# A change to a kernel

A Trainium2 kernel in Tile. Each change is traced through the code before it is run; then its result is given, and at the end why.

## The inputs

From the reference program:

~~~python
D_MODEL = 1024
BATCH = 1
SEQ = 512
DEPTH = 2
ATT_HEAD_DIM = 64
ATT_WIDTH = D_MODEL // 2
ATT_HEADS = ATT_WIDTH // ATT_HEAD_DIM
Q_BLOCK = 128
LRU_WIDTH = D_MODEL
LRU_BLOCK_DIM = 64
LRU_BLOCKS = LRU_WIDTH // LRU_BLOCK_DIM
LRU_CONV = 4
LRU_C = 8.0
RWKV_HEAD_DIM = 64
RWKV_WIDTH = D_MODEL // 2
RWKV_HEADS = RWKV_WIDTH // RWKV_HEAD_DIM
DECAY_LORA = 64
AAA_LORA = 64
GATE_LORA = 128
RWKV_GN_EPS = 64e-5
D_FF = ((8 * D_MODEL // 3 + 127) // 128) * 128
N_BRANCH = 3
N_SUB = 3
N_ADA = 3 * N_SUB
LN_EPS = 1e-5
DEEPNORM_ALPHA = (2 * DEPTH) ** 0.25
DEEPNORM_BETA = (8 * DEPTH) ** -0.25
ATT_COLS = 3 * ATT_WIDTH + ATT_HEADS
LRU_COLS = 2 * LRU_WIDTH
RWKV_COLS = 3 * RWKV_WIDTH + DECAY_LORA + AAA_LORA + GATE_LORA
GATE_COLS = N_BRANCH * D_MODEL
D_IN = ATT_COLS + LRU_COLS + RWKV_COLS + GATE_COLS
kernel_name = "hybrid_fox_rglru_rwkv7_macaron_deepnorm"
~~~

The reference program's inputs, by name, type and shape:

~~~text
x: float32 [1, 512, 1024]
c: float32 [1, 1024]
ada_w: float32 [2, 1024, 9216]
ada_b: float32 [2, 9216]
ln_g: float32 [2, 3, 1024]
ln_b: float32 [2, 3, 1024]
ffn_up: float32 [2, 2, 1024, 5632]
ffn_down: float32 [2, 2, 2816, 1024]
w_in: float32 [2, 1024, 8456]
fox_f_bias: float32 [2, 8]
lru_conv_w: float32 [2, 4, 1024]
lru_conv_b: float32 [2, 1024]
lru_ga_w: float32 [2, 16, 64, 64]
lru_ga_b: float32 [2, 1024]
lru_gx_w: float32 [2, 16, 64, 64]
lru_gx_b: float32 [2, 1024]
lru_lambda: float32 [2, 1024]
rwkv_mu: float32 [2, 1792]
rwkv_w0: float32 [2, 512]
rwkv_w2: float32 [2, 64, 512]
rwkv_a0: float32 [2, 512]
rwkv_a2: float32 [2, 64, 512]
rwkv_g2: float32 [2, 128, 512]
rwkv_k_k: float32 [2, 512]
rwkv_k_a: float32 [2, 512]
rwkv_r_k: float32 [2, 8, 64]
rwkv_gn_w: float32 [2, 512]
rwkv_gn_b: float32 [2, 512]
w_proj_a: float32 [2, 512, 1024]
w_proj_b: float32 [2, 1024, 1024]
w_proj_c: float32 [2, 512, 1024]
w_out: float32 [2, 1024, 1024]
~~~

## The kernel

This version passes the check below. Parts that the changes do not touch are left out, as marked.

~~~python
import math
from contextlib import ExitStack
import concourse.bass as bass
import concourse.tile as tile
from concourse import mybir
from concourse._compat import with_exitstack
from concourse.masks import make_identity
F32 = mybir.dt.float32
F32R = mybir.dt.float32r
AF = mybir.ActivationFunctionType
ALU = mybir.AluOpType
PSUM = bass.MemoryType.PSUM
P = 128
S = 512
D = 1024
DFF = 2816
NT = S // P
KB = D // P
ALPHA = 4 ** 0.25
LN_EPS = 1e-5
U8 = mybir.dt.uint8
I32 = mybir.dt.int32
H = 8
DH = 64
NC = S // 64
WBASE = {"raw": 3, "hi": 4}
WEXT = {"raw": 0, "hi": 5}
BANKS = {"g": 2, "s": 3, "r": 2, "c": 1}
WIDE = {"g": "ggrr", "s": "sssc"}
CHUNKS = (4, 4, 4, 5, 5)
GELU = math.sqrt(2 / math.pi)
EXPC = math.exp(-0.5)
GN_EPS = 64e-5
LRU_C = 8.0
GATED = 8
GBUF = 2
O_ATT, O_LRU, O_RWKV, O_GATE = 0, 1544, 3592, 5384
VECS = [("lru_conv_w", 32), ("lru_conv_b", 8), ("lru_ga_b", 8), ("lru_gx_b", 8), ("lru_lambda", 8),
        ("rwkv_mu", 14), ("rwkv_w0", 4), ("rwkv_a0", 4), ("rwkv_k_k", 4), ("rwkv_k_a", 4), ("rwkv_r_k", 4),
        ("rwkv_gn_w", 4), ("rwkv_gn_b", 4)]
HALVES = (("lru_ga_b", 8), ("lru_gx_b", 8), ("rwkv_w0", 4), ("rwkv_a0", 4))
class Trunk:
    def __init__(self, ctx, tc, a, out):
        self.tc, self.nc, self.a, self.out = tc, tc.nc, a, out
        self.bg = []
        self.n = 0
        self.on_pool = False
        self.wmode, self.wcount = "all", {"raw": -1, "hi": -1}
        self.cp = ctx.enter_context(tc.tile_pool(name="const", bufs=1))
        self.wp = ctx.enter_context(tc.tile_pool(name="weights", bufs=1))
        self.sp = ctx.enter_context(tc.tile_pool(name="small", bufs=3))
        self.pp = ctx.enter_context(tc.tile_pool(name="psum", bufs=1, space=PSUM))
        self.wide, self.turn = True, {"g": -1, "s": -1}
        self.dp = ctx.enter_context(tc.tile_pool(name="spill", bufs=1, space=bass.MemoryType.DRAM))
        self.xs = self.dp.tile([S, D], F32, name="xspill")
        self.gd = self.dp.tile([max(GATED, 1), P, S], F32, name="gspill")
        nc, cp = self.nc, self.cp
        self.hhi = cp.tile([P, KB, S], F32R, name="hhi")
        self.hlo = cp.tile([P, KB, S], F32R, name="hlo")
        self.ident = cp.tile([P, P], F32, name="ident")
        make_identity(nc, self.ident)
        self.ones = cp.tile([P, P], F32, name="ones")
        nc.vector.memset(self.ones, 1.0)
        self.mhalf = cp.tile([P, 8], F32, name="mhalf")
        nc.vector.memset(self.mhalf, -0.5)
    def masks(self):
        nc, cp = self.nc, self.cp
        with self.tc.tile_pool(name="mk", bufs=1) as mp:
            s = mp.tile([P, 64], I32, name="mk_s")
            t = mp.tile([P, 64], I32, name="mk_t")
            x = mp.tile([P, 64], I32, name="mk_x")
            e = mp.tile([P, 64], I32, name="mk_e")
            f = mp.tile([P, 64], I32, name="mk_f")
            nc.gpsimd.iota(s, pattern=[[0, 64]], base=0, channel_multiplier=1)
            nc.gpsimd.iota(t, pattern=[[1, 64]], base=0, channel_multiplier=0)
            nc.vector.tensor_scalar(out=s, in0=s, scalar1=63, scalar2=None, op0=ALU.bitwise_and)
            nc.vector.tensor_tensor(out=x, in0=s, in1=t, op=ALU.bitwise_xor)
            self.mq = cp.tile([P, 6, 64], U8, name="mq")
            self.mt = cp.tile([P, 6, 64], U8, name="mt")
            for l in range(6):
                nc.vector.tensor_scalar(out=e, in0=x, scalar1=l, scalar2=None, op0=ALU.arith_shift_right)
                nc.vector.tensor_scalar(out=e, in0=e, scalar1=1, scalar2=None, op0=ALU.is_equal)
                for pos, m in ((t, self.mq), (s, self.mt)):
                    nc.vector.tensor_scalar(out=f, in0=pos, scalar1=l, scalar2=1, op0=ALU.arith_shift_right,
                                            op1=ALU.bitwise_and)
                    nc.vector.tensor_tensor(out=f, in0=f, in1=e, op=ALU.bitwise_and)
                    nc.vector.tensor_copy(m[:, l, :], f)
            nc.vector.tensor_tensor(out=e, in0=t, in1=s, op=ALU.is_gt)
            nc.vector.tensor_tensor(out=f, in0=t, in1=s, op=ALU.is_ge)
            self.amask = cp.tile([P, 2, P], F32, name="amask")
            for par in range(2):
                r0, a0 = (0, 64) if par == 0 else (64, 0)
                nc.vector.tensor_copy(self.amask[:, par, r0 : r0 + 64], f)
                nc.vector.tensor_copy(self.amask[:, par, a0 : a0 + 64], e)
        self.id64 = cp.tile([P, 64], F32, name="id64")
        nc.vector.tensor_copy(self.id64[0:64], self.ident[0:64, 0:64])
        nc.vector.tensor_copy(self.id64[64:P], self.ident[64:P, 64:P])
        self.hones = cp.tile([P, P], F32, name="hones")
        nc.vector.memset(self.hones, 0.0)
        nc.vector.memset(self.hones[0:64, 0:64], 1.0)
        nc.vector.memset(self.hones[64:P, 64:P], 1.0)
        self.causal = cp.tile([P, P], F32, name="causal")
        nc.vector.memset(self.causal, 0.0)
        nc.gpsimd.affine_select(out=self.causal, in_=self.causal, pattern=[[-1, P]], compare_op=ALU.is_ge,
                                fill=-1e30, base=0, channel_multiplier=1)
    def nm(self, s):
        self.n += 1
        return f"{s}_{self.n}"
    def ps(self, tag):
        if self.wide:
            self.turn[tag] = i = (self.turn[tag] + 1) % 4
            tag = WIDE[tag][i]
        return self.pp.tile([P, 512], F32, tag=tag, bufs=BANKS[tag], name=self.nm("p" + tag))
    def open_res(self):
        self.res = ExitStack()
        self.lp = self.res.enter_context(self.tc.tile_pool(name=self.nm("res"), bufs=1, reuse_waits="tile"))
        self.xt = self.lp.tile([P, NT, D], F32, name=self.nm("xt"))
        self.gb = self.lp.tile([P, D], F32, name=self.nm("gb"))
        self.lng = self.lp.tile([P, D], F32, name=self.nm("lng"))
        self.lnb = self.lp.tile([P, D], F32, name=self.nm("lnb"))
    def slot(self, kind):
        nb, ne = WBASE[kind], WEXT[kind]
        if self.wmode == "base" or not ne:
            return self.wp, nb
        if self.wmode == "ext":
            return self.we, ne
        i = self.wcount[kind] = (self.wcount[kind] + 1) % (nb + ne)
        return (self.wp, nb) if i < nb else (self.we, ne)
    def open_we(self):
        self.wes = ExitStack()
        self.we = self.wes.enter_context(self.tc.tile_pool(name=self.nm("we"), bufs=1, reuse_waits="tile"))
        self.ap = self.we
    def raw(self, *aps):
        pool, n = self.slot("raw")
        t = pool.tile([P, 2048], F32, tag="raw", bufs=n, name=self.nm("raw"))
        views, o = [], 0
        for ap in aps:
            k, c = ap.shape[1], ap.shape[2]
            v = t[:, o : o + k * c].rearrange("p (k c) -> p k c", k=k)
            self.nc.sync.dma_start(out=v, in_=ap)
            views.append(v)
            o += k * c
        return views
    def split_w(self, v, pool=None, bufs=None):
        k, c = v.shape[1], v.shape[2]
        if pool is None:
            pool, bufs = self.slot("hi")
        hi = pool.tile([P, k, c], F32R, tag="hi", bufs=bufs, name=self.nm("hi"))
        lo = pool.tile([P, k, c], F32R, tag="lo", bufs=bufs, name=self.nm("lo"))
        self.nc.scalar.activation(hi, v, AF.Copy)
        eng = self.nc.gpsimd if self.on_pool else self.nc.vector
        eng.tensor_tensor(out=lo, in0=v, in1=hi.bitcast(F32), op=ALU.subtract)
        return hi, lo
    def mm3(self, ps, lhi, llo, rhi, rlo, start, stop):
        mm = self.nc.tensor.matmul
        mm(out=ps, lhsT=lhi, rhs=rhi, start=start, stop=False)
        mm(out=ps, lhsT=lhi, rhs=rlo, start=False, stop=False)
        mm(out=ps, lhsT=llo, rhs=rhi, start=False, stop=stop)
    def bg_step(self, n=1):
        for _ in range(n):
            while self.bg:
                try:
                    next(self.bg[0])
                    break
                except StopIteration:
                    self.bg.pop(0)
            if not self.bg:
                return
    def bg_drain(self):
        while self.bg:
            self.bg_step()
    def load_c(self):
        nc = self.nc
        c8 = self.lp.tile([P, D], F32, tag="tmp", bufs=1, name="c8")[0:KB, 0:P]
        nc.sync.dma_start(out=c8, in_=self.a["c"].rearrange("o (k p) -> (o k) p", p=P))
        ps = self.ps("s")
        nc.tensor.transpose(ps[:, 0:KB], c8, self.ident[0:KB, 0:KB])
        self.cact = self.cp.tile([P, KB], F32, name="cact")
        nc.scalar.activation(self.cact, ps[:, 0:KB], AF.Silu)
    def ada_start(self, l, v, acc):
        self.nc.gpsimd.memset(acc, 0.0)
        self.nc.sync.dma_start(out=acc[0:1, :], in_=self.a["ada_b"][l : l + 1, v * D : (v + 1) * D])
        return acc
    def ada(self, l, v, dst, add, mul, acc=None):
        nc = self.nc
        w = self.a["ada_w"][l, :, v * D : (v + 1) * D].rearrange("(k p) f -> p k f", p=P)
        acc = self.ada_start(l, v, self.ap.tile([P, D], F32, tag="acc", bufs=1, name=self.nm("acc"))) if acc is None else acc
        for kk in range(KB // 2):
            (r,) = self.raw(w[:, 2 * kk : 2 * kk + 2, :])
            for i in range(2):
                k = 2 * kk + i
                nc.vector.scalar_tensor_tensor(out=acc, in0=r[:, i, :], scalar=self.cact[:, k : k + 1], in1=acc,
                                               op0=ALU.mult, op1=ALU.add)
            yield
        ps = self.ps("s")
# ... lines 196 to 200 left out
    def spread(self, g):
        for h in range(2):
            ps = self.ps("s")
            for i in range(4):
                k = 4 * h + i
                self.nc.tensor.matmul(out=ps[:, i * P : (i + 1) * P], lhsT=g[:, k : k + 1].to_broadcast([P, P]),
                                      rhs=self.ident, start=True, stop=True)
            self.nc.vector.tensor_copy(self.gb[:, h * 512 : (h + 1) * 512], ps)
    def col(self, name):
        return self.cp.tile([P, KB], F32, tag=name, bufs=2, name=self.nm(name))
    def rstd(self, ssum, n, eps):
        w = ssum.shape[1]
        v = self.sp.tile([P, w], F32, tag=f"var{w}", bufs=3 if w == 1 else 2, name=self.nm("var"))
        self.nc.vector.tensor_scalar(out=v, in0=ssum, scalar1=1.0 / n, scalar2=eps, op0=ALU.mult, op1=ALU.add)
        r = self.sp.tile([P, w], F32, tag=f"rstd{w}", bufs=3 if w == 1 else 2, name=self.nm("rstd"))
        self.nc.gpsimd.tensor_tensor(out=r, in0=v, in1=self.mhalf[:, 0:w], op=ALU.pow)
        return r
    def stats(self, x, s):
        nc = self.nc
        nm = self.sp.tile([P, 1], F32, tag="nm", name=self.nm("nm"))
        nc.vector.tensor_scalar(out=nm, in0=s, scalar1=-1.0 / D, scalar2=None, op0=ALU.mult)
        junk = self.lp.tile([P, D], F32, tag="xn", bufs=2, name=self.nm("junk"))
        ss = self.sp.tile([P, 1], F32, tag="ss", name=self.nm("ss"))
        nc.scalar.activation(junk, x, AF.Square, bias=nm, accum_out=ss)
        return nm, self.rstd(ss, D, LN_EPS)
    def modulate(self, t, s, sub):
        self.affine(t, self.turned(self.normed(t, s), "s"), *self.mods[sub])
    def normed(self, t, s):
        nc = self.nc
        x = self.xt[:, t, :]
        nm, r = self.stats(x, s)
        nr = self.sp.tile([P, 1], F32, tag="nr", name=self.nm("nr"))
        nc.vector.tensor_tensor(out=nr, in0=nm, in1=r, op=ALU.mult)
        xn = self.lp.tile([P, D], F32, tag="xn", bufs=2, name=self.nm("xn"))
        nc.scalar.activation(xn, x, AF.Identity, bias=nr, scale=r)
        return xn
    def turned(self, xn, tag):
        pss = [self.ps(tag), self.ps(tag)]
        for k in range(KB):
            self.nc.tensor.transpose(pss[k // 4][:, k % 4 * P : (k % 4 + 1) * P], xn[:, k * P : (k + 1) * P], self.ident)
        return pss
    def affine(self, t, pss, sc1, sh, g):
        nc = self.nc
        hf = self.lp.tile([P, KB, P], F32, tag="hf", bufs=1, name=self.nm("hf"))
# ... lines 245 to 255 left out
    def load_ln(self, l, s):
        nc = self.nc
        nc.sync.dma_start(out=self.lng, in_=self.a["ln_g"][l, s : s + 1, :].broadcast_to([P, D]))
        nc.sync.dma_start(out=self.lnb, in_=self.a["ln_b"][l, s : s + 1, :].broadcast_to([P, D]))
    def finish(self, t, pss, nxt, add_alpha):
        nc = self.nc
        x = self.xt[:, t, :]
        tmp = self.lp.tile([P, D], F32, tag="tmp", bufs=1, name=self.nm("tmp"))
        s2 = self.sp.tile([P, 2], F32, tag="s2", name=self.nm("s2"))
# ... lines 265 to 269 left out
        s = self.sp.tile([P, 1], F32, tag="s", name=self.nm("s"))
# ... lines 271 to 273 left out
        s = self.sp.tile([P, 1], F32, tag="s", name=self.nm("s"))
# ... lines 275 to 282 left out
    def token_major(self, acc, lhs, rhs, first, last, kbs, by_tile, then=None):
        todo = [(t, k) for t in range(NT) for k in kbs] if by_tile else [(t, k) for k in kbs for t in range(NT)]
        for t, k in todo:
            tk = slice(t * P, (t + 1) * P)
            (ahi, alo), (whi, wlo) = lhs(k), rhs(k)
            for h in range(2):
                c = slice(h * 512, (h + 1) * 512)
                self.mm3(acc[t][h], ahi[:, tk], alo[:, tk], whi[:, 0, c], wlo[:, 0, c], k == first, k == last)
            if by_tile and k == last and t:
                then(t - 1)
        if by_tile:
            then(NT - 1)
    def accumulators(self, early):
        tags = [early] * 2 + ["g" if early == "s" else "s"] * 2
        return [[self.ps(tag), self.ps(tag)] for tag in tags]
    def ffn(self, l, f, sub, nxt, begin):
        nc = self.nc
        up = self.a["ffn_up"][l, f].rearrange("(k p) f -> p k f", p=P)
        down = self.a["ffn_down"][l, f].rearrange("(k p) f -> p k f", p=P)
        with self.tc.tile_pool(name=self.nm("ffn"), bufs=1, reuse_waits="tile") as fp:
            def up_load(b, n):
                u, g = (up[:, :, o + b * P : o + (b + n) * P] for o in (0, DFF))
                if n == 2:
                    (u,), (g,) = self.raw(u), self.raw(g)
                else:
                    u, g = self.raw(u, g)
                return [[r[:, :, i * P : (i + 1) * P] for r in (u, g)] for i in range(n)]
            def up_mm(pss, ws, a, b):
                for ps, w in zip(pss, ws):
                    self.gemm_part(ps, w, a, b)
            def up_act(pss, hi, lo):
                su = fp.tile([P, S], F32, tag="su", bufs=2, name=self.nm("su"))
                nc.scalar.activation(su, pss[0], AF.Silu)
                nc.vector.tensor_tensor(out=su, in0=pss[1], in1=su, op=ALU.mult)
                self.split_act(su, hi, lo)
            b0 = 0
            for c, n in enumerate(CHUNKS):
# ... lines 320 to 323 left out
                ahi = fp.tile([P, n, S], F32R, tag="ahi", name=self.nm("ahi"))
                alo = fp.tile([P, n, S], F32R, tag="alo", name=self.nm("alo"))
# ... lines 326 to 358 left out
                for j in range(0, n, 2):
                    m = min(2, n - j)
                    (r,) = self.raw(down[:, b0 + j : b0 + j + m, :])
                    for i in range(m):
                        if last and j + i == WEXT["hi"]:
# ... lines 364 to 367 left out
                def evict(t):
                    x = self.xt[:, t, :]
                    tmp = self.lp.tile([P, D], F32, tag="tmp", bufs=1, name=self.nm("tmp"))
                    for h in range(2):
                        cc = slice(h * 512, (h + 1) * 512)
                        nc.vector.tensor_tensor(out=tmp[:, cc], in0=acc[t][h], in1=self.gb[:, cc], op=ALU.mult)
                        nc.vector.scalar_tensor_tensor(out=x[:, cc], in0=x[:, cc], scalar=ALPHA if c == 0 else 1.0,
                                                       in1=tmp[:, cc], op0=ALU.mult, op1=ALU.add)
# ... lines 376 to 380 left out
    def load_vecs(self, l):
        nc, cp = self.nc, self.cp
        rows = sum(n for _, n in VECS)
        vcol = cp.tile([P, rows], F32, tag="vcol", bufs=2, name=self.nm("vcol"))
        self.voff = {}
        t = self.lp.tile([P, D], F32, tag="tmp", bufs=1, name=self.nm("vrow"))[0:rows, 0:P]
# ... lines 387 to 401 left out
        omu = cp.tile([P, 14], F32, tag="omu", bufs=2, name=self.nm("omu"))
        oka = cp.tile([P, 4], F32, tag="oka", bufs=2, name=self.nm("oka"))
# ... lines 404 to 406 left out
        half = cp.tile([P, 24], F32, tag="vhalf", bufs=2, name=self.nm("vhalf"))
# ... lines 408 to 414 left out
    def vec(self, name, i, n=1):
        o = self.voff[name] + i
        return self.vcol[:, o : o + n]
    def tanh_half(self, out, src, name, i):
        o = sum(n for k, n in HALVES[: [k for k, _ in HALVES].index(name)]) + i
        self.nc.scalar.activation(out, src, AF.Tanh, bias=self.vhalf[:, o : o + 1], scale=0.5)
    def softplus_neg(self, y, pool, tag):
        nc = self.nc
        shape = list(y.shape)
        T = lambda n: pool.tile(shape, F32, tag=tag + n, name=self.nm(tag + n))
# ... lines 425 to 437 left out
        nc.vector.tensor_tensor(out=p, in0=p, in1=e, op=ALU.add)
        return p
    def gemm_fm(self, w, ps):
        self.gemm_part(ps, self.split_w(w), 0, S)
    def gemm_part(self, ps, ws, a, b):
        hi, lo = ws
        for k in range(KB):
            self.mm3(ps[:, a:b], hi[:, k, :], lo[:, k, :], self.hhi[:, k, a:b], self.hlo[:, k, a:b], k == 0, k == KB - 1)
    def shift(self, ps, i, dst):
        nc = self.nc
        nc.scalar.activation(dst, ps, AF.Copy, scale=self.omu[:, i : i + 1])
        nc.vector.scalar_tensor_tensor(out=dst[:, 1:S], in0=ps[:, 0 : S - 1], scalar=self.vec("rwkv_mu", i),
                                       in1=dst[:, 1:S], op0=ALU.mult, op1=ALU.add)
    def split_act(self, src, hi, lo):
        self.nc.scalar.activation(hi, src, AF.Copy)
        self.nc.vector.tensor_tensor(out=lo, in0=src, in1=hi.bitcast(F32), op=ALU.subtract)
    def rwkv_pair(self, l, p, rp):
        nc = self.nc
        V = lambda name: self.vec("rwkv_" + name, p)
        Z = lambda n: rp.tile([P, S], F32, tag="z", bufs=7, name=self.nm(n))
        T1 = lambda n, shape: rp.tile(shape, F32, tag=n, bufs=1, name=self.nm(n))
# ... lines 459 to 461 left out
        w2a2, g2 = T1("w2a2", [P, P]), T1("g2", [P, P])
# ... lines 463 to 472 left out
        L = Z("L")
# ... lines 474 to 481 left out
        Pp = T1("Pp", [P, NC, 65])
# ... lines 483 to 493 left out
        rn = self.sp.tile([P, 8], F32, tag="rn", bufs=2, name=self.nm("rn"))
# ... lines 495 to 504 left out
        AR = T1("AR", [P, NT, 4, 64])
# ... lines 506 to 515 left out
        pc = self.sp.tile([P, NC], F32, tag="pc", bufs=2, name=self.nm("pc"))
# ... lines 517 to 532 left out
        UV = T1("UV", [P, NC, P])
# ... lines 534 to 540 left out
        KT = T1("KT", [P, NC, P])
# ... lines 542 to 552 left out
        AM = T1("AM", [P, 2, NC, P])
# ... lines 554 to 568 left out
        Q = T1("Q", [P, 8, 64])
        T, Y = (Z(n).rearrange("p (u c) -> p u c", u=8) for n in "TY")
        for m in (Q, T):
            nc.gpsimd.tensor_copy(m, self.id64.unsqueeze(1).to_broadcast([P, 8, 64]))
        HV = ((slice(0, 64), 1, 0), (slice(64, P), 0, 64))
        def xt(half, u):
            r, par, c0 = HV[half]
            return AM[r, u // 4, 2 * (u % 4) + par, c0 : c0 + 64]
        def rounds(lhs, rhs, w=64, o=0):
            ps = [self.ps("r"), self.ps("r")]
            rows = [slice(64 * half + o, 64 * half + o + w) for half in range(2)]
            for u in range(8):
                for half in range(2):
                    mm(out=ps[half][rows[half], u * w : (u + 1) * w], lhsT=lhs(half, u), rhs=rhs(half, u), start=True, stop=True)
            return [ps[half][rows[half], 0 : 8 * w].rearrange("p (u c) -> p u c", u=8) for half in range(2)]
        def pred(dst, mask, src):
            for half in range(2):
                r = HV[half][0]
                nc.vector.copy_predicated(dst[r], mask[r].unsqueeze(1).to_broadcast([64, 8, 64]), src[half])
        of = lambda m: (lambda half, u: m[HV[half][0], u, :])
# ... lines 589 to 619 left out
        S0, SP, UX = T1("S0", [P, P]), T1("SP", [P, P]), T1("UX", [P, P])
# ... lines 621 to 634 left out
            nc.vector.tensor_copy(UX[ru], px[ru])
            if c < NC - 1:
                ts(out=SP, in0=S0, scalar1=pc[:, c : c + 1], scalar2=None, op0=ALU.mult)
            for hh in range(2):
                mm(out=pu[ru, hh * 64 : hh * 64 + 64], lhsT=Q[ru, 4 * hh + t, :], rhs=UX[ru, hh * 64 : hh * 64 + 64],
                   start=True, stop=True)
            act(UV[ru, c, :], pu[ru], AF.Copy)
            for hh in range(2):
                mm(out=px[rv, hh * 64 : hh * 64 + 64], lhsT=AM[:, hh, c, cr : cr + 64],
                   rhs=UV[:, c, hh * 64 : hh * 64 + 64], start=False, stop=True, skip_group_check=True)
            if c < NC - 1:
                for hh in range(2):
                    r = slice(64 * hh, 64 * hh + 64)
                    mm(out=pst[r], lhsT=KT[:, c, hh * 64 : hh * 64 + 64], rhs=UV[:, c, hh * 64 : hh * 64 + 64],
                       start=True, stop=True)
                for hh in range(2):
                    r = slice(64 * hh, 64 * hh + 64)
                    stt(out=S0[r, r], in0=pst[r], scalar=pc[r, c : c + 1], in1=SP[r, r], op0=ALU.mult, op1=ALU.add)
            nc.vector.tensor_copy(Yt[rv, t, :], px[rv])
            yield
        y3 = Yt.rearrange("p t (h v) -> p (t h) v", h=2)
        sm = self.sp.tile([P, 8], F32, tag="gsum", bufs=2, name=self.nm("gsum"))
        nc.vector.tensor_reduce(out=sm, in_=y3, op=ALU.add, axis=mybir.AxisListType.X)
        ts(out=sm, in0=sm, scalar1=-1.0 / DH, scalar2=None, op0=ALU.mult)
        bc = lambda v: v.unsqueeze(2).to_broadcast([P, 8, DH])
        tt(out=y3, in0=y3, in1=bc(sm), op=ALU.add)
        yq = Z("yq")
        act(yq, Yt.rearrange("p t c -> p (t c)"), AF.Square)
        sv = self.sp.tile([P, 8], F32, tag="gvar", bufs=2, name=self.nm("gvar"))
        nc.vector.tensor_reduce(out=sv, in_=yq.rearrange("p (g v) -> p g v", v=DH), op=ALU.add, axis=mybir.AxisListType.X)
        rg = self.rstd(sv, DH, GN_EPS)
        tt(out=y3, in0=y3, in1=bc(rg), op=ALU.mult)
        yield
        py = self.ps("r")
        for t in range(NT):
            nc.tensor.transpose(py[:, t * P : (t + 1) * P], Yt[:, t, :], self.ident)
        o = Z("o")
        act(o, py, AF.Identity, bias=V("gn_b"), scale=V("gn_w"))
        tt(out=o, in0=o, in1=bv, op=ALU.add)
        pg = self.ps("r")
        mm(out=pg, lhsT=g2, rhs=self.sgl, start=True, stop=True)
        tt(out=self.rout[:, p, :], in0=o, in1=pg, op=ALU.mult)
        yield
    def fox_prelude(self, l, ap):
        nc = self.nc
        (w,) = self.raw(self.w_in[:, :, 1536:1544])
        hi, lo = self.split_w(w)
        fb = ap.tile([P, H], F32, tag="fbias", name=self.nm("fbias"))
        nc.scalar.dma_start(out=fb, in_=self.a["fox_f_bias"][l : l + 1, :].broadcast_to([P, H]))
        ps = self.ps("s")
        for k in range(KB):
            self.mm3(ps[0:H, :], hi[:, k, :], lo[:, k, :], self.hhi[:, k, :], self.hlo[:, k, :], k == 0, k == KB - 1)
        yf = ap.tile([P, S], F32, tag="e", bufs=2, name=self.nm("yf"))[0:H, :]
        nc.vector.tensor_copy(yf, ps[0:H, :])
        ps = self.ps("s")
        for t in range(NT):
            nc.tensor.transpose(ps[:, t * H : (t + 1) * H], yf[:, t * P : (t + 1) * P], self.ident[0:H, 0:H])
        y = ap.tile([P, NT, H], F32, tag="fy", name=self.nm("fy"))
        nc.vector.tensor_tensor(out=y, in0=ps[:, 0 : NT * H].rearrange("p (t h) -> p t h", t=NT),
                                in1=fb.unsqueeze(1).to_broadcast([P, NT, H]), op=ALU.add)
        sp = self.softplus_neg(y, ap, "fsp")
        ps = self.ps("s")
        for t in range(NT):
            nc.tensor.transpose(ps[0:H, t * P : (t + 1) * P], sp[:, t, :], self.ident)
        nF = ap.tile([P, S], F32, tag="e", bufs=2, name=self.nm("nF"))[0:H, :]
        ones = self.ones[0:H, 0:1].to_broadcast([H, S])
        nc.vector.tensor_tensor_scan(out=nF, data0=ones, data1=ps[0:H, :], initial=0.0, op0=ALU.mult, op1=ALU.add)
        nc.vector.tensor_scalar(out=nF, in0=nF, scalar1=8.0, scalar2=None, op0=ALU.mult)
        self.nF = self.dp.tile([H, S], F32, tag="nF", bufs=2, name=self.nm("nFd"))
        nc.sync.dma_start(out=self.nF, in_=nF)
    def fox_pair(self, l, p, ap):
        nc = self.nc
        mm = nc.tensor.matmul
        qs = ap.tile([P, S], F32, tag="q", bufs=1, name=self.nm("q"))
        ks = ap.tile([P, S], F32, tag="k", bufs=1, name=self.nm("k"))
        vs = ap.tile([P, NT, P], F32, tag="v", bufs=1, name=self.nm("v"))
        nc.scalar.activation(qs, self.gemm("aq", p), AF.Copy)
        yield 5.2
        nc.vector.tensor_copy(ks, self.gemm("ak", p))
        yield 5.2
        vf = ap.tile([P, S], F32, tag="e", bufs=2, name=self.nm("vf"))
        nc.vector.tensor_copy(vf, self.gemm("av", p))
        pv = self.ps("s")
        for t in range(NT):
            nc.tensor.transpose(pv[:, t * P : (t + 1) * P], vf[:, t * P : (t + 1) * P], self.ident)
        nc.scalar.activation(vs.rearrange("p t c -> p (t c)"), pv, AF.Copy)
        yield 5.2
        ot = ap.tile([P, NT, P], F32, tag="ot", bufs=1, name=self.nm("ot"))
        for hh in range(2):
            h = 2 * p + hh
            r = slice(64 * hh, 64 * hh + 64)
            fb = ap.tile([P, S], F32, tag="fb", bufs=2, name=self.nm("fb"))
            nc.sync.dma_start(out=fb, in_=self.nF[h : h + 1, :].broadcast_to([P, S]))
            yield 0.9
            for i in range(NT):
                n = i * P
                fm = ap.tile([P, P], F32, tag="fm", bufs=2, name=self.nm("fm"))
                nc.gpsimd.tensor_tensor(out=fm, in0=fb[:, n : n + P], in1=self.causal, op=ALU.add)
                sc = self.ps("s")
                mm(out=sc[:, 0 : n + P], lhsT=qs[r, n : n + P], rhs=ks[r, 0 : n + P], start=True, stop=True)
                e = ap.tile([P, S], F32, tag="e", bufs=2, name=self.nm("e"))
                m = self.sp.tile([P, 2], F32, tag="mx", name=self.nm("mx"))
                nc.vector.tensor_tensor_reduce(out=e[:, n : n + P], in0=sc[:, n : n + P], in1=fm, scale=0.125,
                                               scalar=-3e38, op0=ALU.add, op1=ALU.max, accum_out=m[:, 0:1])
                last = m[:, 0:1]
                if i:
                    nc.vector.tensor_tensor_reduce(out=e[:, 0:n], in0=sc[:, 0:n], in1=fb[:, 0:n], scale=0.125,
                                                   scalar=last, op0=ALU.add, op1=ALU.max, accum_out=m[:, 1:2])
                    last = m[:, 1:2]
                nm = self.sp.tile([P, 1], F32, tag="nmx", name=self.nm("nmx"))
                nc.vector.tensor_scalar(out=nm, in0=last, scalar1=-1.0, scalar2=None, op0=ALU.mult)
                rs = self.sp.tile([P, 1], F32, tag="rsum", name=self.nm("rsum"))
                nc.scalar.activation(e[:, 0 : n + P], e[:, 0 : n + P], AF.Exp, bias=nm, accum_out=rs)
                nc.vector.reciprocal(rs, rs)
                yield 0.2 * (i + 1)
                pt = self.ps("s")
                for j in range(i + 1):
                    nc.tensor.transpose(pt[:, j * P : (j + 1) * P], e[:, j * P : (j + 1) * P], self.ident)
                et = ap.tile([P, S], F32, tag="et", bufs=2, name=self.nm("et"))
                if i % 2:
                    nc.scalar.activation(et[:, 0 : n + P], pt[:, 0 : n + P], AF.Copy)
                else:
                    nc.vector.tensor_copy(et[:, 0 : n + P], pt[:, 0 : n + P])
                po = self.ps("s")
                for j in range(i + 1):
                    mm(out=po[:, 0:64], lhsT=et[:, j * P : (j + 1) * P], rhs=vs[:, j, hh * 64 : hh * 64 + 64],
                       start=j == 0, stop=j == i)
                nc.vector.tensor_scalar(out=ot[:, i, hh * 64 : hh * 64 + 64], in0=po[:, 0:64], scalar1=rs, scalar2=None,
                                        op0=ALU.mult)
                yield 0.25 * (i + 1)
        po = self.ps("s")
        for t in range(NT):
            nc.tensor.transpose(po[:, t * P : (t + 1) * P], ot[:, t, :], self.ident)
        nc.scalar.activation(self.aout[:, p, :], po, AF.Copy)
        yield 0.5
    def mix_branches(self, l):
        nc = self.nc
        w = self.w_in
        self.wide, self.on_pool = False, True
        with self.tc.tile_pool(name=self.nm("rk"), bufs=1, reuse_waits="tile") as rp:
            self.reset = rp.tile([P, S], F32, tag="reset", name=self.nm("reset"))
            nc.gpsimd.memset(self.reset, 1.0)
            nc.gpsimd.memset(self.reset.rearrange("p (c t) -> p c t", c=NC)[:, :, 0:1], 0.0)
            self.lora = rp.tile([P, S], F32, tag="lora", name=self.nm("lora"))
            self.sgl = rp.tile([P, S], F32, tag="sgl", name=self.nm("sgl"))
            self.pend, self.early = {}, {}
            first = (("wl", 0), ("gl", 0), ("k", 0), ("aq", 0))
            for i, key in enumerate(first):
                ps = self.ps("g" if i < 2 else "s")
                self.early[key] = (ps, self.split_w(self.wcols(*key)))
                self.gemm_part(*self.early[key], 0, 256)
            for key in first:
                self.gemm_part(*self.early[key], 256, S)
            for i, dst in ((0, self.lora), (1, self.sgl)):
                self.shift(self.gemm(("wl", "gl")[i], 0), 12 + i, dst)
            nc.scalar.activation(self.lora[0:64, :], self.lora[0:64, :], AF.Tanh)
            nc.scalar.activation(self.sgl, self.sgl, AF.Tanh, scale=0.5)
            nc.gpsimd.tensor_scalar(out=self.sgl, in0=self.sgl, scalar1=0.5, scalar2=0.5, op0=ALU.mult, op1=ALU.add)
            A = (x for p in range(4) for x in self.rwkv_pair(l, p, rp))
            C = self.gates(l, rp)
            na, steps, ng = 0, 4 * 37, 0
            done, total = 0.0, 4 * 28.0 + 8 * 12.3
            for B in (self.fox(l), self.lru(l)):
                for cost in B:
                    done += cost
                    while na < steps * done / total:
                        with self.tc.high_priority(30):
                            next(A, None)
                        na += 1
                    while ng < GATED * done / total:
                        next(C, None)
                        ng += 1
            for _ in A:
                na += 1
            for _ in C:
                pass
            self.asteps = na
    def gates(self, l, rp):
        for n in range(GATED):
            (w,) = self.raw(self.w_in[:, :, O_GATE + n * P : O_GATE + (n + 1) * P])
            ps = self.ps("g")
            self.gemm_fm(w, ps)
            g = rp.tile([P, S], F32, tag="gate", bufs=GBUF, name=self.nm("gate"))
            self.nc.scalar.activation(g, ps, AF.Tanh, scale=0.5)
            self.nc.scalar.dma_start(out=self.gd[n], in_=g)
            yield
    def rcol(self, key, p):
        o = {"k": O_RWKV + 512, "r": O_RWKV, "v": O_RWKV + 1024, "wl": O_RWKV + 1536, "gl": O_RWKV + 1664,
             "aq": 0, "ak": 512, "av": 1024}[key] + p * P
        return self.w_in[:, :, o : o + P]
    def wcols(self, key, p):
        if (key, p) not in self.pend:
            other = {"k": ("r", p), "aq": ("ak", p), "v": ("v", p + 1), "av": ("av", p + 1), "wl": ("gl", 0)}[key]
            self.pend[key, p], self.pend[other] = self.raw(self.rcol(key, p), self.rcol(*other))
        return self.pend.pop((key, p))
    def gemm(self, key, p):
        if (key, p) in self.early:
            return self.early.pop((key, p))[0]
        ps = self.ps("g")
        self.gemm_part(ps, self.split_w(self.wcols(key, p)), 0, S)
        return ps
    def fox(self, l):
        with self.tc.tile_pool(name=self.nm("at"), bufs=1, reuse_waits="tile") as ap:
            self.fox_prelude(l, ap)
            yield 3.0
            for p in range(4):
                yield from self.fox_pair(l, p, ap)
    def lru(self, l):
        nc = self.nc
        act, tt, stt = nc.scalar.activation, nc.vector.tensor_tensor, nc.vector.scalar_tensor_tensor
        with self.tc.tile_pool(name=self.nm("lru"), bufs=1, reuse_waits="tile") as lp:
            bds = [[lp.tile([P, P], F32, tag=f"bd{i}{g}", name=self.nm("bd")) for g in range(2)] for i in range(2)]
            for t in bds[0] + bds[1]:
                nc.gpsimd.memset(t, 0.0)
            tiny = lp.tile([P, 1], F32, tag="tiny", name=self.nm("tiny"))
            nc.vector.memset(tiny, 1e-35)
            sp = self.softplus_neg(self.vec("lru_lambda", 0, 8), lp, "lsp")
            half = [lp.tile([P, 8], F32, tag=t, name=self.nm(t)) for t in ("cnh", "cposh")]
            for h, c in zip(half, (-LRU_C / 2, LRU_C / 2)):
                nc.vector.tensor_scalar(out=h, in0=sp, scalar1=c, scalar2=None, op0=ALU.mult)
            Z = lambda n: lp.tile([P, S], F32, tag="z", bufs=10, name=self.nm(n))
            for jj in range(0, KB, 2):
                pair = []
                for j in (jj, jj + 1):
                    bd = bds[j % 2]
                    for g, name in enumerate(("lru_ga_w", "lru_gx_w")):
                        for hh in range(2):
                            r = slice(64 * hh, 64 * hh + 64)
                            nc.sync.dma_start(out=bd[g][r, r], in_=self.a[name][l, 2 * j + hh])
                    wx, wy = self.raw(self.w_in[:, :, O_LRU + j * P : O_LRU + (j + 1) * P],
                                      self.w_in[:, :, O_LRU + D + j * P : O_LRU + D + (j + 1) * P])
                    px = self.ps("g")
                    self.gemm_fm(wx, px)
                    xc = Z("xc")
                    cw = lambda i: self.vec("lru_conv_w", i * 8 + j)
                    act(xc, px, AF.Identity, bias=self.vec("lru_conv_b", j), scale=cw(3))
                    for d in (1, 2, 3):
                        stt(out=xc[:, d:S], in0=px[:, 0 : S - d], scalar=cw(3 - d), in1=xc[:, d:S], op0=ALU.mult, op1=ALU.add)
                    yield 5.2
                    py = self.ps("g")
                    self.gemm_fm(wy, py)
                    yield 5.2
                    ge = Z("ge")
                    act(ge, py, AF.Square)
                    nc.vector.tensor_scalar(out=ge, in0=ge, scalar1=GELU * 0.044715, scalar2=GELU, op0=ALU.mult, op1=ALU.add)
                    tt(out=ge, in0=ge, in1=py, op=ALU.mult)
                    act(ge, ge, AF.Tanh)
                    stt(out=ge, in0=ge, scalar=1.0, in1=py, op0=ALU.add, op1=ALU.mult)
                    pr, pi = self.ps("s"), self.ps("s")
                    nc.tensor.matmul(out=pr, lhsT=bd[0], rhs=xc, start=True, stop=True)
                    nc.tensor.matmul(out=pi, lhsT=bd[1], rhs=xc, start=True, stop=True)
                    t, i, a = Z("t"), Z("i"), Z("a")
                    self.tanh_half(t, pr, "lru_ga_b", j)
                    self.tanh_half(i, pi, "lru_gx_b", j)
                    act(a, t, AF.Exp, bias=half[0][:, j : j + 1], scale=half[0][:, j : j + 1])
                    act(t, t, AF.Tanh, bias=half[1][:, j : j + 1], scale=half[1][:, j : j + 1])
                    stt(out=i, in0=i, scalar=1.0, in1=xc, op0=ALU.add, op1=ALU.mult)
                    a2 = xc
                    act(a2, a, AF.Square)
                    stt(out=t, in0=a2, scalar=1.0, in1=t, op0=ALU.add, op1=ALU.mult)
                    pair.append((j, ge, t, i, a))
                    yield 1.9
                for j, ge, t, i, a in pair:
                    act(t, t, AF.Sqrt, bias=tiny, scale=1.0 / 16)
                for j, ge, t, i, a in pair:
                    tt(out=i, in0=i, in1=t, op=ALU.mult)
                    nc.vector.tensor_tensor_scan(out=i, data0=a, data1=i, initial=0.0, op0=ALU.mult, op1=ALU.add)
                    nc.gpsimd.tensor_tensor(out=self.bout[:, j, :], in0=i, in1=ge, op=ALU.mult)
    def mix_merge(self, l):
        nc = self.nc
        br = ((self.a["w_proj_a"], 4, self.aout), (self.a["w_proj_b"], 8, self.bout), (self.a["w_proj_c"], 4, self.rout))
        self.wide, self.on_pool = True, False
        with self.tc.tile_pool(name=self.nm("mg"), bufs=1, reuse_waits="tile") as mp:
            m = mp.tile([P, KB, S], F32, tag="m", name=self.nm("m"))
            self.ap = mp
            for b, (wp, n, src) in enumerate(br):
                wp = wp[l].rearrange("(k p) f -> p k f", p=P)
                hi = [mp.tile([P, S], F32R, tag="ohi", bufs=8, name=self.nm("ohi")) for k in range(n)]
                lo = [mp.tile([P, S], F32R, tag="olo", bufs=8, name=self.nm("olo")) for k in range(n)]
                for k in range(n):
                    self.split_act(src[:, k, :], hi[k], lo[k])
                for jj in range(0, KB, 2):
                    c2 = slice(jj * P, (jj + 2) * P)
                    early = b * KB + jj < GATED
                    if not early:
                        (wg,) = self.raw(self.w_in[:, :, O_GATE + b * D + jj * P : O_GATE + b * D + (jj + 2) * P])
                    (wo,) = self.raw(wp[:, :, c2])
                    for i in range(2):
                        j = jj + i
                        ci = slice(i * P, (i + 1) * P)
                        g = mp.tile([P, S], F32, tag="gate", bufs=3, name=self.nm("gate"))
                        if early:
                            nc.sync.dma_start(out=g, in_=self.gd[b * KB + j])
                        else:
                            pg = self.ps("g")
                            self.gemm_fm(wg[:, :, ci], pg)
                            nc.scalar.activation(g, pg, AF.Tanh, scale=0.5)
                        po = self.ps("g")
                        whi, wlo = self.split_w(wo[:, :, ci])
                        for k in range(n):
                            self.mm3(po, whi[:, k, :], wlo[:, k, :], hi[k], lo[k], k == 0, k == n - 1)
                        if b == 0:
                            nc.vector.scalar_tensor_tensor(out=m[:, j, :], in0=g, scalar=1.0, in1=po, op0=ALU.add, op1=ALU.mult)
                        else:
                            nc.vector.scalar_tensor_tensor(out=g, in0=g, scalar=1.0, in1=po, op0=ALU.add, op1=ALU.mult)
                            nc.vector.tensor_tensor(out=m[:, j, :], in0=m[:, j, :], in1=g, op=ALU.add)
                        self.bg_step()
            for j in range(KB):
                nc.scalar.activation(self.hhi[:, j, :], m[:, j, :], AF.Copy, scale=0.5)
                nc.vector.scalar_tensor_tensor(out=self.hlo[:, j, :], in0=m[:, j, :], scalar=0.5,
                                               in1=self.hhi[:, j, :].bitcast(F32), op0=ALU.mult, op1=ALU.subtract)
    def mixer(self, l, nxt):
        nc = self.nc
        self.wmode = "base"
        self.vcol, self.omu, self.oka, self.vhalf = self.vecs[l]
        self.w_in = self.a["w_in"][l].rearrange("(k p) f -> p k f", p=P)
        with self.tc.tile_pool(name=self.nm("mix"), bufs=1, reuse_waits="tile") as self.mp:
            T = lambda n, k: self.mp.tile([P, k, S], F32, tag=n, name=self.nm(n))
            self.aout, self.rout, self.bout = T("aout", 4), T("rout", 4), T("bout", 8)
            self.mix_branches(l)
            self.mix_merge(l)
        self.open_res()
        self.open_we()
        self.load_ln(l, 1)
        for t in range(NT):
            nc.scalar.dma_start(out=self.xt[:, t, :], in_=self.xs[t * P : (t + 1) * P, :])
        wo = self.a["w_out"][l].rearrange("(k p) f -> p k f", p=P)
        self.bg_drain()
        self.spread(self.mods[l, 1][2])
        self.wmode = "ext"
        with self.tc.tile_pool(name=self.nm("wx"), bufs=1, reuse_waits="tile") as xp:
            acc = self.accumulators("s")
            ws = []
            for k in range(0, KB, 2):
                (r,) = self.raw(wo[:, k : k + 2, :])
                ws += [self.split_w(r[:, i : i + 1, :], *((xp, KB - WEXT["hi"]) if k + i >= WEXT["hi"] else ()))
                       for i in range(2)]
            self.token_major(acc, lambda k: (self.hhi[:, k, :], self.hlo[:, k, :]), lambda k: ws[k], 0, KB - 1,
                             range(KB), True, lambda t: self.finish(t, acc[t], nxt, ALPHA))
        self.wmode = "base"
    def ada_job(self, l, sub, accs=(None, None)):
        sh, sc1, g = self.col("sh"), self.col("sc1"), self.col("gate")
        yield from self.ada(l, 3 * sub, sh, 0.0, 1.0, accs[0])
        yield from self.ada(l, 3 * sub + 1, sc1, 1.0, 1.0, accs[1])
        self.mods[l, sub] = (sc1, sh, g)
        yield from self.ada(l, 3 * sub + 2, g, 0.0, 1.0 if sub == 1 else 0.5)
        self.ready.add((l, sub))
    def run(self, plan):
        nc = self.nc
        self.mods, self.ready, self.vecs = {}, set(), {}
        self.open_res()
        self.open_we()
        l, sub = plan[0]
        self.load_c()
        accs = [self.ada_start(l, 3 * sub + i, self.lp.tile([P, D], F32, tag=tag, bufs=1, name=self.nm("acc")))
# ... lines 990 to 993 left out
        for t in range(NT):
            s = self.sp.tile([P, 1], F32, tag="s", name=self.nm("s"))
            junk = self.lp.tile([P, D], F32, tag="xn", bufs=2, name=self.nm("junk"))
# ... lines 997 to 1029 left out
_INS = ["x", "c", "ada_w", "ada_b", "ln_g", "ln_b", "ffn_up", "ffn_down", "w_in", "fox_f_bias",
# ... lines 1031 to 1033 left out
DEPTH = 2
PLAN = [(l, s) for l in range(DEPTH) for s in range(3)]
@with_exitstack
def trunk(ctx: ExitStack, tc: tile.TileContext, a, out, plan=PLAN):
    Trunk(ctx, tc, a, out).run(plan)
def kernel(**inputs):
# ... lines 1040 to 1044 left out
    for name in _INS:
        v = np.ascontiguousarray(inputs[name])
        arrays[f"in_{name}_dram"] = v
        a[name] = nc.dram_tensor(f"in_{name}_dram", v.shape, mybir.dt.from_np(v.dtype), kind="ExternalInput").ap()
    out = nc.dram_tensor("out_0_dram", (S, D), F32, kind="ExternalOutput").ap()
    with tile.TileContext(nc) as tc:
        trunk(tc, a, out)
    r = run_bass_kernel_spmd(nc, [arrays], core_ids=[0])
    return r.results[0]["out_0_dram"].reshape(1, S, D)
~~~

## The check

Each version is built for the chip and then run in the instruction-level simulator with its race detector on. The run must end, and the outputs must be finite and agree with the reference within bounds. A version can fail by a data race, a semaphore race, a deadlock, NaN or inf, wrong values, a read of memory that it has not written, or a refusal by the build. The simulator fills memory that was never written with NaN and refuses most reads of bytes that still belong to an earlier tile. Tile gives a tile its slot at its first write; tiles of one tag take their slots in the order in which the code first writes them, while other ready work may be reordered; a deadlock over slots is found when the kernel is built.

## Change 1, to the kernel above

~~~diff
--- before.py
+++ after.py
@@ -32,7 +32,7 @@
 EXPC = math.exp(-0.5)
 GN_EPS = 64e-5
 LRU_C = 8.0
-GATED = 8
+GATED = 24
 GBUF = 2
 O_ATT, O_LRU, O_RWKV, O_GATE = 0, 1544, 3592, 5384
 VECS = [("lru_conv_w", 32), ("lru_conv_b", 8), ("lru_ga_b", 8), ("lru_gx_b", 8), ("lru_lambda", 8),
@@ -792,7 +792,7 @@
             nc.gpsimd.tensor_scalar(out=self.sgl, in0=self.sgl, scalar1=0.5, scalar2=0.5, op0=ALU.mult, op1=ALU.add)
             A = (x for p in range(4) for x in self.rwkv_pair(l, p, rp))
             C = self.gates(l, rp)
-            na, steps, ng = 0, 4 * 37, 0
+            na, steps, ng = 0, 4 * 39, 0
             done, total = 0.0, 4 * 28.0 + 8 * 12.3
             for B in (self.fox(l), self.lru(l)):
                 for cost in B:
@@ -824,7 +824,9 @@
         return self.w_in[:, :, o : o + P]
     def wcols(self, key, p):
         if (key, p) not in self.pend:
-            other = {"k": ("r", p), "aq": ("ak", p), "v": ("v", p + 1), "av": ("av", p + 1), "wl": ("gl", 0)}[key]
+            if key in ("v", "av"):
+                return self.raw(self.rcol(key, p))[0]
+            other = {"k": ("r", p), "aq": ("ak", p), "wl": ("gl", 0)}[key]
             self.pend[key, p], self.pend[other] = self.raw(self.rcol(key, p), self.rcol(*other))
         return self.pend.pop((key, p))
     def gemm(self, key, p):
~~~

### Trace

1. Hunks in order.
 a. `GATED` 8 to 24: touches DRAM tile `gd`, the loop in `gates`, its emission rate, and `early` in `mix_merge`.
 b. `steps` 4*37 to 4*39: rate at which `next(A, None)` is drawn.
 c. `wcols`: keys `v` and `av` load one 128-column block alone, where a pair p, p+1 was loaded and the second kept in `pend`; tag `raw`, three slots in mode "base".

2. `gd` is `[max(GATED, 1), P, S]`, now [24,128,512] fp32, 6 MiB of DRAM; no SBUF growth. `gates` slices `O_GATE + n * P`: n=0 gives 5384:5512, n=12 gives 6920:7048, n=23 gives 8328:8456. D_IN is 1544+2048+1792+3072 = 8456, so the last slice ends exactly at the edge.

3. Does every gate exist before its read? The emission test is `while ng < GATED * done / total`. Total is 112+98.4 = 210.4. Fox yields 3+4*(15.6+2*(0.9+2.0+2.5)+0.5) = 110.6; lru yields 98.4; final done is 209.0. 24*209/210.4 = 23.84, so ng reaches 24. `for _ in C: pass` covers any remainder. All of it precedes `mix_merge`.

4. Does the merge read the right block? `early = b * KB + jj < GATED`: largest value is 16+6 = 22, true always. `wg` is never bound and never used, since its use is in the else arm. Index `b * KB + j`: b=0 j=0 is 0, b=1 j=3 is 11, b=2 j=7 is 23. Column b*1024+j*128 equals n*128, the old direct slice. Both paths apply Tanh with scale 0.5 to the same gemm on the same `hhi`/`hlo`, which are rewritten only at the merge's end.

5. DRAM ordering: `scalar.dma_start(out=self.gd[n])` then `sync.dma_start(out=g, in_=self.gd[...])`. The Trainium skill (DMA page) says a DMA reading what an earlier one wrote needs that DMA's completion semaphore. `gd` is a `dp.tile`, so Tile records write and read and makes the wait; layer 1's rewrite after layer 0's read is tracked likewise.

6. Raw slots, old pairing: the `v` and `av` partners could hold two of three slots for a whole pair. Now `return self.raw(self.rcol(key, p))[0]` gives one view [128,8,128], consumed at once by `split_w` in `gemm`. `av` p=3 slices 1408:1536, inside the attention columns; `v` p=3 ends at O_RWKV+1536.

7. Can three raw tiles now be held with a fourth wanted? Holders across a yield: `r` after `k`, `ak` after `aq`, and in lru `wy` after `wx`. Fox ends before lru begins, so at most two are held together. At the start `gl` is popped before `k` loads, then `r` and `ak` are held; `fox_prelude` takes the third. A gate's raw also takes the third, and is freed by its own split. Slots come free in any order, so circulation through one slot works. Three times as many gates find more room than before.

8. `hi`/`lo`: four slots. The early four fill them in `mix_branches`; their second halves are issued before `gates` starts. Afterwards each split is followed by its gemm in the same step.

9. PSUM tag `g`, two banks while `wide` is false. In lru, `py` is held over `yield 5.2`; `px` is read before its yield. A gate allocated then uses the other bank, read by its Tanh in the same `next(C)`. The open question is whether `rwkv_pair` holds a `g` bank over a yield: its gemm lines are left out. With `py` and a gate that would be three. The printed lines do not show it, and the old rate also placed gates in lru. `fox_pair` reads each gemm before yielding.

10. SBUF tag `gate` in `rp`, two slots: filled by Tanh, freed by the scalar-queue DMA issued right after. The merge's `gate`, three slots, is filled by sync DMA and freed by the vector ops of that j; sync's order of `wo`, g, g matches consumption order.

11. Bank rotation: merge calls to `ps("g")` drop from 40 to 24, both multiples of 4, so the phase is unchanged; `accumulators` takes four turns per tag and covers all eight banks regardless.

12. `steps`: `next(A, None)` tolerates exhaustion, and `for _ in A` drains the rest. 156*209/210.4 gives 155 draws at most. Which A steps fall beside which B steps shifts; `rout` is complete before the merge either way. Values do not depend on it.

13. Weighing: no fault on printed lines. The riskiest new access is the gate read for b=1,2 from `gd`, closed by `for _ in C: pass` and Tile's tracking. The residual risk is a slot deadlock on the `g` banks through the unprinted part of `rwkv_pair`. Forecast: the version should pass.

Verdict before the run: it passes the check (chance of passing: 83 in 100).

### Result

The version passed the check.

## Why change 1 passed

A near version deadlocked:

~~~text
DeadlockException: Deadlock detected!
Tile Pp_1055_6131 (needed by I-6132, InstMemset from kernel.py::483) is waiting for a slot of tag 'Pp' of pool 'rk_485' (bufs=1); all of that tag's slots are held by Pp_783_4775.
Tile raw_711_4406 (needed by I-4407, InstDMACopy from kernel.py::140) is waiting for a slot of tag 'raw' of pool 'weights' (bufs=3); all of that tag's slots are held by raw_549_3576, raw_575_3727, raw_698_4297.
Tile fm_770_4740 (needed by I-4741, InstTensorTensor from kernel.py::732) is waiting for a slot of tag 'fm' of pool 'at_504' (bufs=2); all of that tag's slots are held by fm_745_4659, fm_754_4678.
[cut]
~~~

From that version to this one:

~~~diff
--- before.py
+++ after.py
@@ -825,5 +825,7 @@
     def wcols(self, key, p):
         if (key, p) not in self.pend:
-            other = {"k": ("r", p), "aq": ("ak", p), "v": ("v", p + 1), "av": ("av", p + 1), "wl": ("gl", 0)}[key]
+            if key in ("v", "av"):
+                return self.raw(self.rcol(key, p))[0]
+            other = {"k": ("r", p), "aq": ("ak", p), "wl": ("gl", 0)}[key]
             self.pend[key, p], self.pend[other] = self.raw(self.rcol(key, p), self.rcol(*other))
         return self.pend.pop((key, p))
~~~

The scarce resource is tag `raw`: in mode "base" it has `WBASE` 3 slots. A `raw` slot is released only after its tile's last reader. `wcols` puts two column blocks in one raw tile and parks the second in `pend`, so that tile stays held across yields.

The near version has `GATED = 24` and `4 * 39` but still parks `("v", p + 1)` and `("av", p + 1)`, which stay until the next pair's gemm. Add one more parked half (`r` or `ak`) and all three slots are held. The next raw write in code order then waits on reads that come later in the code. Its message reports the full tag: raw_711_4406 waits while raw_549_3576, raw_575_3727 and raw_698_4297 hold everything. Likely the first two are the `v` and `av` pairs and the third a `k`/`r` or `aq`/`ak` pair; the message does not name them. The `Pp` and `fm` waits likely follow from it.

Here `return self.raw(self.rcol(key, p))[0]` parks nothing. Across a yield at most `r` and one of `ak` or `wy` remain, so a third slot circulates. That rule follows from the code and the slot order Tile keeps. The passing kernel had the same pairing; likely its draw order, with 8 gates and `4 * 37`, avoided a raw write at a full moment.

On a chip. No chip run of this version is shown, and a pass in the simulator leaves that open.

The trace in hindsight. The forecast was right. Steps 6 and 7 decided it: `v` and `av` partners could take two of three slots, and without them at most two parked halves remain. Recounted: cost 110.6 + 98.4 = 209.0, 24 gates, last slice 8328:8456, merge `g` calls 40 to 24. Step 7 did not say that 24 gates and `4 * 39` with the old pairing would deadlock; the near run shows it for the two together, not for either alone. Step 9 rested on left-out lines of `rwkv_pair`; the result settles its doubt, since the build found no deadlock over the two `g` banks. Step 7 also covers only the printed parked halves, and the result agrees.

To carry over. When a change adds loads to a tag whose tiles carry a second half kept for later, count the halves parked across yields at once against `bufs`, and require one slot left to circulate wherever another load of that tag comes in the code before a parked half is read.
